# Phase hand-overs around the output and down projections: placement of the gate SiLU, gate product, last hidden product and table loads, with per-bank PSUM waits

A Trainium2 kernel in raw Bass, reviewed for correctness before it was run.

## The reference

~~~python
import jax, jax.numpy as jnp
from jax import lax
import numpy as np
D_MODEL = 2048
BATCH = 1
SEQ = 256
DEPTH = 1
GRID_W = 64
CTX_LEN = 256
N_MIXERS = 3
CHUNK = 64
EPS = 1e-6
GATE_CLIP = 30.0
FFN_HIDDEN = -(-8 * D_MODEL // (3 * 256)) * 256
HG_DK = 128
HG_HEADS = D_MODEL // HG_DK
HG_KEY_W = HG_HEADS * HG_DK
HG_DV = D_MODEL // HG_HEADS
HG_VAL_W = HG_HEADS * HG_DV
GLA_HEADS = 4
GLA_KEY_W = D_MODEL // 2
GLA_VAL_W = D_MODEL
GLA_DK = GLA_KEY_W // GLA_HEADS
GLA_DV = GLA_VAL_W // GLA_HEADS
GLA_GATE_RANK = 16
GLA_GATE_NORM = 16.0
DN_DK = 128
DN_DV = 128
DN_QK_HEADS = D_MODEL // 128
DN_V_HEADS = 2 * DN_QK_HEADS
DN_KEY_W = DN_QK_HEADS * DN_DK
DN_VAL_W = DN_V_HEADS * DN_DV
DN_QKV_W = 2 * DN_KEY_W + DN_VAL_W
CONV_K = 5
N_HG = (DEPTH + N_MIXERS - 1) // N_MIXERS
N_GLA = (DEPTH + N_MIXERS - 2) // N_MIXERS
N_DN = DEPTH // N_MIXERS
kernel_name = "hybrid_bidir_hgrn2_gla_deltanet_dit"
def _rms_norm(t, w):
    tf = t.astype(jnp.float32)
    y = tf * lax.rsqrt(jnp.mean(tf * tf, axis=-1, keepdims=True) + EPS)
    return (y * w.astype(jnp.float32)).astype(t.dtype)
def _modulate(t, shift, scale):
    return t * (1.0 + scale) + shift
def _l2norm(t):
    return t * lax.rsqrt(jnp.sum(t * t, axis=-1, keepdims=True) + EPS)
def _heads(t, n):
    return jnp.swapaxes(t.reshape(t.shape[:-1] + (n, t.shape[-1] // n)), -3, -2)
def _merge_heads(t):
    t = jnp.swapaxes(t, -3, -2)
    return t.reshape(t.shape[:-2] + (-1,))
def _two_way(fwd, bwd):
    return jnp.stack([fwd, jnp.flip(bwd, axis=-2)])
def _join_ways(o):
    return o[0] + jnp.flip(o[1], axis=-2)
def _split_chunks(t):
    t = t.reshape(t.shape[:-2] + (t.shape[-2] // CHUNK, CHUNK, t.shape[-1]))
    return jnp.moveaxis(t, -3, 0)
def _merge_chunks(t):
    t = jnp.moveaxis(t, 0, -3)
    return t.reshape(t.shape[:-3] + (-1, t.shape[-1]))
def _masked_exp(mask, rel):
    return jnp.where(mask, jnp.exp(jnp.where(mask, rel, 0.0)), 0.0)
def gla_chunk_scan(q, k, v, log_g, s0):
    tri = jnp.tril(jnp.ones((CHUNK, CHUNK), dtype=bool))[:, :, None]
    def step(s, blk):
        qc, kc, vc, gc = blk
        b = jnp.cumsum(gc, axis=-2)
        dec = _masked_exp(tri, b[..., :, None, :] - b[..., None, :, :])
        scores = jnp.einsum('...td,...sd,...tsd->...ts', qc, kc, dec)
        o = (jnp.einsum('...ts,...sv->...tv', scores, vc)
             + jnp.einsum('...td,...dv->...tv', qc * jnp.exp(b), s))
        b_end = b[..., -1, :]
        s_new = (jnp.exp(b_end)[..., :, None] * s
                 + jnp.einsum('...sd,...sv->...dv', kc * jnp.exp(b_end[..., None, :] - b), vc))
        return s_new, o
    s_fin, o = lax.scan(step, s0, tuple(_split_chunks(t) for t in (q, k, v, log_g)))
    return _merge_chunks(o), s_fin
def delta_chunk_scan(q, k, v, beta, log_a, s0):
    strict = jnp.tril(jnp.ones((CHUNK, CHUNK), dtype=bool), -1)
    incl = jnp.tril(jnp.ones((CHUNK, CHUNK), dtype=bool))
    eye = jnp.eye(CHUNK, dtype=jnp.float32)
    dv = v.shape[-1]
    def step(s, blk):
        qc, kc, vc, bc, gc = blk
        g = jnp.cumsum(gc[..., 0], axis=-1)
        rel = g[..., :, None] - g[..., None, :]
        dec_strict = _masked_exp(strict, rel)
        dec_incl = _masked_exp(incl, rel)
        lower = bc * jnp.einsum('...td,...sd->...ts', kc, kc) * dec_strict
        eg = jnp.exp(g)[..., None]
        rhs = jnp.concatenate([bc * vc, bc * eg * kc], axis=-1)
        sol = lax.linalg.triangular_solve(eye + lower, rhs, left_side=True, lower=True,
                                          unit_diagonal=True)
        w = sol[..., :dv] - jnp.einsum('...tk,...kv->...tv', sol[..., dv:], s)
        qk = jnp.einsum('...td,...sd->...ts', qc, kc) * dec_incl
        o = eg * jnp.einsum('...tk,...kv->...tv', qc, s) + jnp.einsum('...ts,...sv->...tv', qk, w)
        s_new = (jnp.exp(g[..., -1])[..., None, None] * s
                 + jnp.einsum('...sk,...sv->...kv', kc * jnp.exp(g[..., -1:] - g)[..., None], w))
        return s_new, o
    s_fin, o = lax.scan(step, s0, tuple(_split_chunks(t) for t in (q, k, v, beta, log_a)))
    return _merge_chunks(o), s_fin
def _gated_out(o, gate, o_norm, w_o):
    o = _merge_heads(_rms_norm(o, o_norm)).astype(gate.dtype)
    return (o * jax.nn.silu(gate)) @ w_o
def _short_conv(t, w, on_grid):
    b, n, ch = t.shape
    if on_grid:
        rows = n // GRID_W
        t = t.reshape(b * rows, GRID_W, ch)
    y = lax.conv_general_dilated(t, w.astype(t.dtype)[:, None, :], (1,),
                                 [(CONV_K // 2, CONV_K // 2)],
                                 dimension_numbers=('NWC', 'WIO', 'NWC'),
                                 feature_group_count=ch)
    return y.reshape(b, n, ch)
def hgrn2_mixer(a_ctx, a_lat, lb, w_in, w_f, o_norm, w_o, ctx_out):
    f32 = jnp.float32
    def prep(a):
        q, v, g = jnp.split(a @ w_in, [HG_KEY_W, HG_KEY_W + HG_VAL_W], axis=-1)
        z = jnp.einsum('bld,wdk->wblk', a, w_f).astype(f32)
        z = jnp.clip(z, -GATE_CLIP, GATE_CLIP)
        log_f = jax.nn.log_sigmoid(z) + jnp.log1p(lb * jnp.exp(-z))
        k = _heads((1.0 - lb) * jax.nn.sigmoid(-z), HG_HEADS)
        log_f = _heads(log_f, HG_HEADS)
        q = _heads(jax.nn.silu(q.astype(f32)), HG_HEADS) * (HG_DK ** -0.5)
        v = _heads(v.astype(f32), HG_HEADS)
        return (_two_way(q, q), _two_way(k[0], k[1]), _two_way(v, v),
                _two_way(log_f[0], log_f[1])), g
    in_c, g_c = prep(a_ctx)
    in_l, g_l = prep(a_lat)
    s0 = jnp.zeros((2, a_lat.shape[0], HG_HEADS, HG_DK, HG_DV), f32)
    o_c, s_c = gla_chunk_scan(*in_c, s0)
    o_l, _ = gla_chunk_scan(*in_l, s_c)
    y_lat = _gated_out(_join_ways(o_l), g_l, o_norm, w_o)
    y_ctx = _gated_out(_join_ways(o_c), g_c, o_norm, w_o) if ctx_out else None
    return y_ctx, y_lat
def gla_mixer(a_ctx, a_lat, w_in, w_g1, w_g2, b_g, o_norm, w_o, ctx_out):
    f32 = jnp.float32
    def prep(a):
        q, k, v, r = jnp.split(a @ w_in, [GLA_KEY_W, 2 * GLA_KEY_W, 2 * GLA_KEY_W + GLA_VAL_W],
                               axis=-1)
        low = jnp.einsum('bld,wdr->wblr', a, w_g1)
        gl = jnp.einsum('wblr,wrk->wblk', low, w_g2) + b_g[:, None, None, :]
        log_a = _heads(jax.nn.log_sigmoid(gl.astype(f32)) / GLA_GATE_NORM, GLA_HEADS)
        q = _heads(q.astype(f32), GLA_HEADS) * (GLA_DK ** -0.5)
        k = _heads(k.astype(f32), GLA_HEADS)
        v = _heads(v.astype(f32), GLA_HEADS)
        return (_two_way(q, q), _two_way(k, k), _two_way(v, v),
                _two_way(log_a[0], log_a[1])), r
    in_c, r_c = prep(a_ctx)
    in_l, r_l = prep(a_lat)
    s0 = jnp.zeros((2, a_lat.shape[0], GLA_HEADS, GLA_DK, GLA_DV), f32)
    o_c, s_c = gla_chunk_scan(*in_c, s0)
    o_l, _ = gla_chunk_scan(*in_l, s_c)
    y_lat = _gated_out(_join_ways(o_l), r_l, o_norm, w_o)
    y_ctx = _gated_out(_join_ways(o_c), r_c, o_norm, w_o) if ctx_out else None
    return y_ctx, y_lat
def gated_deltanet_mixer(a_ctx, a_lat, w_in, conv_w, w_b, w_a, a_log, dt_bias, o_norm, w_o,
                         ctx_out):
    f32 = jnp.float32
    rep = DN_V_HEADS // DN_QK_HEADS
    def prep(a, on_grid):
        qkv, z = jnp.split(a @ w_in, [DN_QKV_W], axis=-1)
        qkv = jax.nn.silu(_short_conv(qkv, conv_w, on_grid)).astype(f32)
        q, k, v = jnp.split(qkv, [DN_KEY_W, 2 * DN_KEY_W], axis=-1)
        q = jnp.repeat(_l2norm(_heads(q, DN_QK_HEADS)), rep, axis=-3) * (DN_DK ** -0.5)
        k = jnp.repeat(_l2norm(_heads(k, DN_QK_HEADS)), rep, axis=-3)
        v = _heads(v, DN_V_HEADS)
        beta = jax.nn.sigmoid(jnp.einsum('bld,wdh->wblh', a, w_b).astype(f32))
        dt = jax.nn.softplus(jnp.einsum('bld,wdh->wblh', a, w_a).astype(f32)
                             + dt_bias.astype(f32)[:, None, None, :])
        log_decay = -jnp.exp(a_log.astype(f32))[:, None, None, :] * dt
        beta = jnp.swapaxes(beta, -1, -2)[..., None]
        log_decay = jnp.swapaxes(log_decay, -1, -2)[..., None]
        return (_two_way(q, q), _two_way(k, k), _two_way(v, v),
                _two_way(beta[0], beta[1]), _two_way(log_decay[0], log_decay[1])), z
    in_c, z_c = prep(a_ctx, False)
    in_l, z_l = prep(a_lat, True)
    s0 = jnp.zeros((2, a_lat.shape[0], DN_V_HEADS, DN_DK, DN_DV), f32)
    o_c, s_c = delta_chunk_scan(*in_c, s0)
    o_l, _ = delta_chunk_scan(*in_l, s_c)
    y_lat = _gated_out(_join_ways(o_l), z_l, o_norm, w_o)
    y_ctx = _gated_out(_join_ways(o_c), z_c, o_norm, w_o) if ctx_out else None
    return y_ctx, y_lat
def _swiglu(t, w_gate, w_up, w_down):
    return (jax.nn.silu(t @ w_gate) * (t @ w_up)) @ w_down
def setup_inputs(seed: int = 0) -> dict:
    key = jax.random.key(seed)
    ks = iter(jax.random.split(key, 40))
    f32 = jnp.float32
    def nrm(shape, fan_in=1, scale=1.0):
        return jax.random.normal(next(ks), shape, f32) * (scale * fan_in ** -0.5)
    def gain(shape):
        return 1.0 + 0.02 * jax.random.normal(next(ks), shape, f32)
    dt = jnp.exp(jax.random.uniform(next(ks), (N_DN, 2, DN_V_HEADS), f32,
                                    minval=np.log(1e-3), maxval=np.log(1e-1)))
    return {
        "x": nrm((BATCH, SEQ, D_MODEL)),
        "c": nrm((BATCH, D_MODEL)),
        "ctx": nrm((BATCH, CTX_LEN, D_MODEL)),
        "c_ctx": nrm((D_MODEL,)),
        "w_ada": nrm((DEPTH, D_MODEL, 6 * D_MODEL), D_MODEL, 0.5),
        "b_ada": nrm((DEPTH, 6 * D_MODEL), 1, 0.01),
        "norm_mix": gain((DEPTH, D_MODEL)),
        "norm_ffn": gain((DEPTH, D_MODEL)),
        "hg_lb_logits": nrm((DEPTH, HG_KEY_W), 1, 0.5),
        "hg_w_in": nrm((N_HG, D_MODEL, HG_KEY_W + 2 * HG_VAL_W), D_MODEL),
        "hg_w_f": nrm((N_HG, 2, D_MODEL, HG_KEY_W), D_MODEL),
        "hg_o_norm": gain((N_HG, HG_DV)),
        "hg_w_o": nrm((N_HG, HG_VAL_W, D_MODEL), HG_VAL_W),
        "gla_w_in": nrm((N_GLA, D_MODEL, 2 * GLA_KEY_W + 2 * GLA_VAL_W), D_MODEL),
        "gla_w_g1": nrm((N_GLA, 2, D_MODEL, GLA_GATE_RANK), D_MODEL),
        "gla_w_g2": nrm((N_GLA, 2, GLA_GATE_RANK, GLA_KEY_W), GLA_GATE_RANK),
        "gla_b_g": nrm((N_GLA, 2, GLA_KEY_W), 1, 0.1),
        "gla_o_norm": gain((N_GLA, GLA_DV)),
        "gla_w_o": nrm((N_GLA, GLA_VAL_W, D_MODEL), GLA_VAL_W),
        "dn_w_in": nrm((N_DN, D_MODEL, DN_QKV_W + DN_VAL_W), D_MODEL),
        "dn_conv": nrm((N_DN, CONV_K, DN_QKV_W), CONV_K),
        "dn_w_b": nrm((N_DN, 2, D_MODEL, DN_V_HEADS), D_MODEL),
        "dn_w_a": nrm((N_DN, 2, D_MODEL, DN_V_HEADS), D_MODEL),
        "dn_a_log": jnp.log(jax.random.uniform(next(ks), (N_DN, 2, DN_V_HEADS), f32,
                                               minval=1.0, maxval=16.0)),
        "dn_dt_bias": dt + jnp.log(-jnp.expm1(-dt)),
        "dn_o_norm": gain((N_DN, DN_DV)),
        "dn_w_o": nrm((N_DN, DN_VAL_W, D_MODEL), DN_VAL_W),
        "ffn_w_gate": nrm((DEPTH, D_MODEL, FFN_HIDDEN), D_MODEL),
        "ffn_w_up": nrm((DEPTH, D_MODEL, FFN_HIDDEN), D_MODEL),
        "ffn_w_down": nrm((DEPTH, FFN_HIDDEN, D_MODEL), FFN_HIDDEN),
        "final_norm": gain((D_MODEL,)),
    }
def reference(x, c, ctx, c_ctx, w_ada, b_ada, norm_mix, norm_ffn, hg_lb_logits, hg_w_in, hg_w_f,
              hg_o_norm, hg_w_o, gla_w_in, gla_w_g1, gla_w_g2, gla_b_g, gla_o_norm, gla_w_o,
              dn_w_in, dn_conv, dn_w_b, dn_w_a, dn_a_log, dn_dt_bias, dn_o_norm, dn_w_o,
              ffn_w_gate, ffn_w_up, ffn_w_down, final_norm):
    p = jax.nn.softmax(hg_lb_logits.astype(jnp.float32), axis=0)
    lower_bounds = jnp.cumsum(p, axis=0) - p[0]
    s_lat = jax.nn.silu(c)[:, None, :]
    s_ctx = jax.nn.silu(c_ctx)
    h_lat, h_ctx = x, ctx
    for i in range(DEPTH):
        keep_ctx = i < DEPTH - 1
        m_lat = jnp.split(s_lat @ w_ada[i] + b_ada[i], 6, axis=-1)
        m_ctx = jnp.split(s_ctx @ w_ada[i] + b_ada[i], 6, axis=-1)
        a_lat = _modulate(_rms_norm(h_lat, norm_mix[i]), m_lat[0], m_lat[1])
        a_ctx = _modulate(_rms_norm(h_ctx, norm_mix[i]), m_ctx[0], m_ctx[1])
        kind, j = i % N_MIXERS, i // N_MIXERS
        if kind == 0:
            y_ctx, y_lat = hgrn2_mixer(a_ctx, a_lat, lower_bounds[i], hg_w_in[j], hg_w_f[j],
                                       hg_o_norm[j], hg_w_o[j], keep_ctx)
        elif kind == 1:
            y_ctx, y_lat = gla_mixer(a_ctx, a_lat, gla_w_in[j], gla_w_g1[j], gla_w_g2[j],
                                     gla_b_g[j], gla_o_norm[j], gla_w_o[j], keep_ctx)
        else:
            y_ctx, y_lat = gated_deltanet_mixer(a_ctx, a_lat, dn_w_in[j], dn_conv[j], dn_w_b[j],
                                                dn_w_a[j], dn_a_log[j], dn_dt_bias[j],
                                                dn_o_norm[j], dn_w_o[j], keep_ctx)
        h_lat = h_lat + m_lat[2] * y_lat
        h_lat = h_lat + m_lat[5] * _swiglu(
            _modulate(_rms_norm(h_lat, norm_ffn[i]), m_lat[3], m_lat[4]),
            ffn_w_gate[i], ffn_w_up[i], ffn_w_down[i])
        if keep_ctx:
            h_ctx = h_ctx + m_ctx[2] * y_ctx
            h_ctx = h_ctx + m_ctx[5] * _swiglu(
                _modulate(_rms_norm(h_ctx, norm_ffn[i]), m_ctx[3], m_ctx[4]),
                ffn_w_gate[i], ffn_w_up[i], ffn_w_down[i])
    return _rms_norm(h_lat, final_norm)
_drawn_inputs = setup_inputs
def setup_inputs(seed=0):
    import zlib
    import numpy as np
    out = dict(_drawn_inputs(seed))
    spreads = {}
    factors = {'ctx': 8.0,
     'c_ctx': 8.0,
     'b_ada': 4.989,
     'norm_mix': 8.0,
     'norm_ffn': 21.368,
     'hg_w_f': 3.543,
     'hg_o_norm': 8.0,
     'final_norm': 7.656}
    for name, (base, spread) in spreads.items():
        noise = np.random.default_rng([zlib.crc32(name.encode()), seed]).standard_normal(out[name].shape)
        drawn = base * np.exp(spread * noise) if base else spread * noise
        out[name] = __import__('jax').numpy.asarray(drawn.astype(out[name].dtype))
    for name, factor in factors.items():
        out[name] = (out[name] * factor).astype(out[name].dtype)
    return out
~~~

## The kernel before

This version passed the check below.

Parts that the change does not touch are left out, as marked.

~~~python
from contextlib import ExitStack
import numpy as np
import concourse.bass as bass
from concourse import mybir
F32 = mybir.dt.float32
F32R = mybir.dt.float32r
U32 = mybir.dt.uint32
ALU = mybir.AluOpType
ACT = mybir.ActivationFunctionType
EXP_LN = "natural_log_exp_and_others"
P = 128
D = 2048
T = 256
TT = 2 * T
KD = D // P
HEADS = 16
PAIRS = HEADS // 2
GROUPS = PAIRS // 2
HALVES = [64, 32, 16, 8, 4, 2, 1]
NL = len(HALVES)
FF = 5632
KF = FF // P
FG = FF // 512
EPS = 1e-6
CLIP = 30.0
QSCALE = float(P) ** -0.5
CW = 1024
RAW = 4
SPL = 2
BODY = 32
C_B = KD * 4
C_G = C_B + GROUPS * BODY
C_WO = C_G + 4 * 8
C_FF = C_WO + KD * 2
C_DN = C_FF + FG * 16
CHUNKS = C_DN + KF * 2
PADA = 8 * KD
R_NMIX, R_NFFN, R_FIN, R_LB, R_C, R_CCTX, R_ONORM = 0, 16, 32, 48, 64, 80, 96
VROWS = 97
# ... lines 40 to 43 left out
def tasks_tail(p):
    out = []
    for s, head, stretched in ((-11, HEADS - 4, False), (-3, HEADS - 3, False), (5, HEADS - 2, True), (14, HEADS - 1, True)):
        for j in range(13):
            at = s + (6 * j) // 5 if stretched else s + j
# ... lines 49 to 51 left out
def positions():
    for g in range(GROUPS):
        for p in range(BODY):
            kind = "Z" if p % 16 >= 8 else "VQ"
            tasks = [(j, 4 * g + off) for j, off in tasks_at(p) if 4 * g + off >= 0]
            yield C_B + g * BODY + p, kind, 2 * g + p // 16, p % 8, tasks
    for p in range(32):
        yield C_G + p, "G", p // 8, p % 8, tasks_tail(p)
def build(nc, x, c, ctx, c_ctx, w_ada, b_ada, norm_mix, norm_ffn, lb_logits, w_in, w_f, o_norm, w_o,
# ... lines 61 to 71 left out
    with stack:
        def sb(name, shape, dt=F32):
            return stack.enter_context(nc.sbuf_tensor(name, shape, dt))
        def sem(name):
            return stack.enter_context(nc.semaphore(name))
# ... lines 77 to 82 left out
        xin = arena[:, 0:4 * D].rearrange("p (t d) -> p t d", t=4)
        h1 = arena[:, 0:KF * T].rearrange("p (k t) -> p k t", k=KF)
        outb = arena[:, 0:2 * D].rearrange("p (t d) -> p t d", t=2)
        pair = [arena[:, b * 6144:(b + 1) * 6144] for b in range(2)]
# ... lines 87 to 134 left out
        xdram = nc.dram_tensor("x_features", [P, KD * T], F32, kind="Internal").ap()
        bank = [stack.enter_context(nc.psum_tensor(f"bank{i}", [P, 512], F32)) for i in range(4)]
        score = stack.enter_context(nc.psum_tensor("score", [P, 2, 512], F32))
        mx = stack.enter_context(nc.psum_tensor("mx", [P, 512], F32))
        ob = stack.enter_context(nc.psum_tensor("ob", [P, 512], F32))
# ... lines 140 to 162 left out
        s_lo = sem("lo_ready")
        s_used = sem("chunk_used")
        s_aw = [sem(f"aw_in{i}") for i in range(2)]
        s_az = sem("ada_cleared")
# ... lines 167 to 197 left out
        s_or = sem("outputs_rstd")
        s_on = sem("outputs_normed")
        s_gev = sem("gate_evacuated")
        s_y = sem("y_gated")
        s_yh = sem("y_hi")
# ... lines 203 to 207 left out
        s_hm = sem("h_mean_square")
        s_hr = sem("h_rstd")
        s_ht = sem("h_scaled")
        s_fa = sem("ffn_in")
        s_fg = sem("ffn_gate")
        s_fgs = sem("ffn_gate_silu")
        s_fh = sem("ffn_hidden")
        s_dn = sem("down_summed")
        s_fo = sem("final_h")
# ... lines 217 to 227 left out
        def _(sp):
# ... lines 229 to 242 left out
            def load(ck):
# ... lines 244 to 251 left out
                elif ck < C_G:
# ... lines 253 to 259 left out
                    sp.dma_start(d3[:, :, 256:512], b[:, kk:kk + 2, cb:cb + 256]).then_inc(s_raw[slot], 16)
                elif ck < C_WO:
                    u, r = divmod(ck - C_G, 8)
                    d3 = dst.rearrange("p (k n) -> p k n", k=2)
                    col = 2 * D + u * 512
                    two(slot, d3, win[:, 2 * r:2 * r + 2, col:col + 512])
                elif ck < C_FF:
                    k, half = divmod(ck - C_WO, 2)
                    two(slot, dst, wo[k, :, half * CW:(half + 1) * CW])
                elif ck < C_DN:
                    u, r = divmod(ck - C_FF, 8)
                    d3 = dst.rearrange("p (k n) -> p k n", k=2)
                    two(slot, d3, wgu[u % 2][:, 2 * r:2 * r + 2, (u // 2) * 512:(u // 2) * 512 + 512])
                else:
                    k, half = divmod(ck - C_DN, 2)
                    two(slot, dst, wdn[k, :, half * CW:(half + 1) * CW])
            for ck in range(CHUNKS):
                load(ck)
# ... lines 278 to 281 left out
                if 0 <= i < PADA:
# ... lines 283 to 285 left out
                    sp.dma_start(aw[:, i % 2, :], wada[k, :, 2 * D + e * CW:2 * D + (e + 1) * CW]).then_inc(s_aw[i % 2], 16)
                if ck == C_WO:
                    sp.wait_ge(s_on, HEADS)
                    sp.wait_ge(s_xs, 16)
                    sp.dma_start(xres, xdram.rearrange("p (k t) -> p k t", k=KD)).then_inc(s_xb, 16)
            for i in range(4):
                sp.wait_ge(s_fe, i + 1)
                sp.wait_ge(s_feo, i + 1)
                half = slice(i % 2 * CW, (i % 2 + 1) * CW)
                sp.dma_start(orows[i // 2][:, half], outb[:, i // 2, half]).then_inc(s_out, 16)
            sp.wait_ge(s_out, 64)
        @block.gpsimd
# ... lines 298 to 319 left out
        def _(act):
            def hi(ck):
                act.wait_ge(s_raw[ck % RAW], 32 * (ck // RAW + 1))
                if ck >= SPL:
                    act.wait_ge(s_used, ck - SPL + 1)
                act.activation(whi[:, ck % SPL, :], raw[:, ck % RAW, :], ACT.Copy).then_inc(s_hi, 1)
            act.wait_ge(s_vec, 1)
            act.activation(cs[:, :, 0], vec[:, R_C:R_C + KD], ACT.Silu)
            act.activation(cs[:, :, 1], vec[:, R_CCTX:R_CCTX + KD], ACT.Silu).then_inc(s_cs, 1)
            act.preload_act_table_set(EXP_LN)
            act.wait_ge(s_cs, 1)
            act.wait_ge(s_lb, 1)
# ... lines 332 to 337 left out
            def mod_rows(q):
                act.wait_ge(s_used, KD * (q + 1))
                if q:
                    act.wait_ge(s_at, q)
# ... lines 342 to 372 left out
            UNITS = ((0, 0), (1, 0), (0, 1), (1, 1))
            def gate_exps(pr, i):
                d, h = UNITS[i]
                b = pr % 2
                K = keyq[b][:, h, 2 * d, :]
# ... lines 378 to 388 left out
            def gate_sigmoid(pr, i):
                d, h = UNITS[i]
                K = keyq[pr % 2][:, h, 2 * d, :]
                act.wait_ge(s_zy, 2 * (4 * pr + i) + 1)
                act.activation(K, K, ACT.Exp, scale=-1.0).then_inc(s_zk, 1)
            def queries(pr):
                b = pr % 2
                act.wait_ge(s_used, C_B + 16 * pr + 8)
                if pr >= 2:
                    act.wait_ge(s_sc, 4 * (2 * pr - 2))
                    act.wait_ge(s_xm, 2 * pr - 2)
                    act.wait_ge(s_em, 2 * pr - 2)
                act.activation(keyq[b][:, :, 1, T:TT], bank[2][:, :].rearrange("p (h t) -> p h t", h=2),
                               ACT.Silu).then_inc(s_qev, 1)
                act.preload_act_table_set(EXP_LN)
            def scan(j, n):
                m = n % 2
# ... lines 406 to 423 left out
                if j == 2:
                    act.wait_ge(s_sub, 2 * n + 1)
                    act.activation(eseq[:, :, 0:3 * T], eseq[:, :, 0:3 * T], ACT.Exp).then_inc(s_el, 1)
                if j == 3:
                    act.wait_ge(s_sub, 2 * n + 2)
                    act.activation(eseq[:, :, 3 * T:NL * T], eseq[:, :, 3 * T:NL * T], ACT.Exp).then_inc(s_el, 1)
                if j == 7:
                    for d in range(2):
                        act.wait_ge(s_tr, 2 * n + d + 1)
                        act.activation(kt[:, d, :, :], (mx, ob)[d][:, 0:384].rearrange("p (j t) -> p j t", j=3),
                                       ACT.Copy).then_inc(s_kt, 1)
                if j == 8:
                    act.wait_ge(s_st, n + 1)
                    act.activation(state[:, 0, :, :], mx[:, 0:256].rearrange("p (d v) -> p d v", d=2),
                                   ACT.Copy).then_inc(s_s1, 1)
                if j == 10:
                    act.wait_ge(s_o, n + 1)
                    act.activation(osq, ob[:, 0:T], ACT.Square).then_inc(s_osq, 1)
                if j == 11:
                    act.wait_ge(s_om, n + 1)
                    if n:
                        act.wait_ge(s_on, n)
                    act.activation(rstd[:, 0:T], mx[:, 0:T], ACT.Ln, bias=eps[:, :], scale=1.0 / P).then_inc(s_ol, 1)
                    act.wait_ge(s_ol, n + 1)
                    act.activation(rstd[:, 0:T], rstd[:, 0:T], ACT.Exp, scale=-0.5).then_inc(s_or, 1)
            def gate_silu(u):
                act.wait_ge(s_used, C_G + 8 * (u + 1))
                for i in range(2):
                    if u:
                        act.wait_ge(s_y, 2 * u)
                    else:
                        act.wait_ge(s_zy, 8 * PAIRS)
                    act.activation(zt[:, i, 0, :], bank[2 * (u % 2) + i][:, :], ACT.Silu).then_inc(s_gev, 1)
                act.preload_act_table_set(EXP_LN)
            for ck, kind, u, r, tasks in positions():
                if ck > C_B + KD // 2:
                    hi(ck)
                p = ck % 16
                z = C_B + 16 <= ck < C_G + 16
                if z and 1 <= p < 5:
                    gate_exps((ck - C_B) // 16 - 1, p - 1)
                if kind == "G" and r == 0 and u:
                    gate_silu(u - 1)
                for j, n in tasks:
                    scan(j, n)
                if z and 2 <= p < 6:
                    gate_sigmoid((ck - C_B) // 16 - 1, p - 2)
                if C_B + KD // 2 < ck <= C_B + PADA + 2:
                    ada_product(ck - C_B - 3)
                if kind == "Z" and r == 0:
                    queries(u)
            gate_silu(3)
            for k in range(KD):
                act.wait_ge(s_y, 2 * (k // 4) + (k % 4) // 2 + 1)
                if k >= 2:
                    act.wait_ge(s_used, C_WO + 2 * (k - 1))
                else:
                    act.wait_ge(s_used, C_WO)
                act.activation(yhi[:, k % 2, :], oT[:, k, :], ACT.Copy).then_inc(s_yh, 1)
                hi(C_WO + 2 * k)
                hi(C_WO + 2 * k + 1)
            hi(C_FF)
            for n, k in enumerate(LAST_BANK_FIRST):
                act.wait_ge(s_h, n + 1)
                if n >= 2:
                    act.wait_ge(s_hm, n - 1)
                act.activation(sq[:, n % 2, 0:T], hT[:, k, :], ACT.Square).then_inc(s_hq, 1)
            act.wait_ge(s_hm, KD)
            act.activation(rstd[:, 0:T], ob[:, 0:T], ACT.Ln, bias=eps[:, :], scale=1.0 / D).then_inc(s_hr, 1)
            act.wait_ge(s_hr, 1)
            act.activation(rstd[:, 0:T], rstd[:, 0:T], ACT.Exp, scale=-0.5).then_inc(s_hr, 1)
            act.wait_ge(s_av, 8)
            for k in range(KD):
                act.wait_ge(s_ht, k + 1)
                act.activation(ahi[:, k, 0:T], scaled(k), ACT.Identity, bias=mod[:, 3, k:k + 1]).then_inc(s_ah, 1)
                if k % 2 == 1:
                    hi(C_FF + k // 2 + 1)
            for u in range(2 * FG):
                for r in range(8):
                    ck = C_FF + 8 * u + r
                    if ck > C_FF + KD // 2:
                        hi(ck)
                    if r == 0 and u % 2 == 1:
                        j = u // 2
                        act.wait_ge(s_used, C_FF + 8 * u)
                        if j:
                            act.wait_ge(s_fh, 2 * j)
                        for i in range(2):
                            act.activation(sq[:, i, :], bank[i][:, :], ACT.Silu).then_inc(s_fgs, 1)
            act.preload_act_table_set(EXP_LN)
            for k in range(KF):
                act.wait_ge(s_fh, 2 * (k // 4) + (k % 4) // 2 + 1)
                if k >= 2:
                    act.wait_ge(s_used, C_DN + 2 * (k - 1))
                else:
                    act.wait_ge(s_used, C_FF)
                act.activation(yhi[:, k % 2, :], h1[:, k, :], ACT.Copy).then_inc(s_yh, 1)
                hi(C_DN + 2 * k)
                hi(C_DN + 2 * k + 1)
            for n, k in enumerate(SECOND_BANK_FIRST):
                act.wait_ge(s_fo, n + 1)
                if n >= 2:
                    act.wait_ge(s_fm, n - 1)
                act.activation(sq[:, n % 2, 0:T], hT[:, k, :], ACT.Square).then_inc(s_fq, 1)
            act.wait_ge(s_fm, KD)
            act.activation(fsum, bank[1][0:1, 0:T], ACT.Copy).then_inc(s_fe1, 1)
            act.wait_ge(s_fm, KD + 1)
            act.activation(rcol[:, 0, :], bank[1][:, T:T + 2], ACT.Ln, bias=eps[:, :], scale=1.0 / D).then_inc(s_fr, 1)
            act.wait_ge(s_fr, 1)
            act.activation(rcol[:, 1, :], rcol[:, 0, :], ACT.Exp, scale=-0.5).then_inc(s_fr, 1)
            act.wait_ge(s_fr, 2)
            for i in range(1, 8, 2):
                act.wait_ge(s_ft, i + 1)
                act.activation(outb[:, i // 4, (i % 4) * 512:(i % 4 + 1) * 512], all8[2 + i % 6], ACT.Copy,
                               scale=rcol[:, 1, i // 4:i // 4 + 1]).then_inc(s_feo, 1)
        def hidden(dve, j):
            dve.wait_ge(s_used, C_FF + 16 * (j + 1))
            for i in range(2):
                dve.wait_ge(s_fgs, 2 * j + i + 1)
                k = 4 * j + 2 * i
                dve.tensor_tensor(h1[:, k:k + 2, :], sq[:, i, :].rearrange("p (k t) -> p k t", k=2),
                                  bank[2 + i][:, :].rearrange("p (k t) -> p k t", k=2), ALU.mult).then_inc(s_fh, 1)
        @block.vector
        def _(dve):
            def lo(ck):
                dve.wait_ge(s_hi, ck + 1)
                dve.tensor_tensor(wlo[:, ck % SPL, :], raw[:, ck % RAW, :], whi[:, ck % SPL, :].bitcast(F32),
                                  ALU.subtract).then_inc(s_lo, 1)
            dve.memset(ones[:, :], 1.0)
            dve.memset(eps[:, :], EPS).then_inc(s_one, 1)
            dve.wait_ge(s_vecT, 1)
            dve.tensor_copy(vec[:, :], mx[:, 0:VROWS]).then_inc(s_vec, 1)
            dve.tensor_copy(bias[:, :], mx[:, 128:224]).then_inc(s_vec, 1)
# ... lines 557 to 621 left out
            UNITS = ((0, 0), (1, 0), (0, 1), (1, 1))
            def clip_gates(pr):
                dve.wait_ge(s_used, C_B + 16 * (pr + 1))
                if pr >= 2:
                    dve.wait_ge(s_cum, 2 * pr - 2)
# ... lines 627 to 629 left out
            def log_gates(pr, i):
# ... lines 631 to 633 left out
                G, K = gates[b][:, h, d, :], keyq[b][:, h, 2 * d, :]
# ... lines 635 to 639 left out
            def keys(pr, i):
                d, h = UNITS[i]
                K = keyq[pr % 2][:, h, 2 * d, :]
                dve.wait_ge(s_zk, 4 * pr + i + 1)
                dve.tensor_scalar(K, K, oml[:, 2 * pr + h:2 * pr + h + 1], None, ALU.mult).then_inc(s_k, 1)
            def values(pr):
                dve.wait_ge(s_used, C_B + 16 * pr + 8)
                if pr >= 2:
                    dve.wait_ge(s_o, 2 * pr - 2)
# ... lines 649 to 651 left out
            def scale_queries(pr):
                dve.wait_ge(s_qev, pr + 1)
                Q = keyq[pr % 2][:, :, 1, T:TT]
# ... lines 655 to 697 left out
            def scan(j, n):
                b, hh, m = (n // 2) % 2, n % 2, n % 2
                G, KQ = gates[b], keyq[b]
# ... lines 701 to 749 left out
                    dve.wait_ge(s_s1, n + 1)
                    for d in range(2):
                        last = dve.scalar_tensor_tensor(out=state[:, 1, d, :], in0=state[:, 0, d, :],
                                                        scalar=etot[:, m, d:d + 1],
                                                        in1=mx[:, 256 + d * P:384 + d * P], op0=ALU.mult, op1=ALU.add)
                    last.then_inc(s_s2, 1)
                if j == 12:
                    dve.wait_ge(s_or, n + 1)
                    dve.scalar_tensor_tensor(out=oT[:, n, :], in0=ob[:, 0:T], scalar=vec[:, R_ONORM:R_ONORM + 1],
                                             in1=rstd[:, 0:T], op0=ALU.mult, op1=ALU.mult).then_inc(s_on, 1)
            def gate_outputs(u):
                for i in range(2):
                    dve.wait_ge(s_gev, 2 * u + i + 1)
                    dve.wait_ge(s_on, 4 * u + 2 * i + 2)
                    v = oT[:, 4 * u + 2 * i:4 * u + 2 * i + 2, :]
                    dve.tensor_tensor(v, v, zt[:, i, 0, :].rearrange("p (k t) -> p k t", k=2), ALU.mult).then_inc(s_y, 1)
            def add_modulation(e):
                dve.wait_ge(s_ap, e + 1)
                v = mod[:, 2 + e // 2, (e % 2) * 8:(e % 2) * 8 + 8]
                o = 2 * KD + 8 * e
                dve.tensor_tensor(v, bank[3][:, 0:8], bias[:, o:o + 8], ALU.add).then_inc(s_av, 1)
            for ck, kind, u, r, tasks in positions():
                if ck > C_B + KD // 2:
                    lo(ck)
                if kind == "Z" and r == 1:
                    scale_queries(u)
                p = ck % 16
                if 2 <= p < 7 and C_B + 16 <= ck < C_G + 7:
                    pr = (ck - C_B) // 16 - 1
                    if p <= 5:
                        log_gates(pr, p - 2)
                    if p >= 3:
                        keys(pr, p - 3)
                if kind == "G" and r == 1 and u:
                    gate_outputs(u - 1)
                if ada_at(ck) is not None:
                    add_modulation(ada_at(ck))
                for j, n in tasks:
                    scan(j, n)
                if kind == "Z" and r == 0:
                    values(u)
                if p == 0 and C_B + 16 <= ck <= C_G:
                    clip_gates((ck - C_B) // 16 - 1)
            gate_outputs(3)
            for k in range(KD):
                dve.wait_ge(s_yh, k + 1)
                dve.wait_ge(s_y, 2 * (k // 4) + (k % 4) // 2 + 1)
                dve.tensor_tensor(ylo[:, k % 2, :], oT[:, k, :], yhi[:, k % 2, :].bitcast(F32), ALU.subtract).then_inc(s_yl, 1)
                lo(C_WO + 2 * k)
                lo(C_WO + 2 * k + 1)
            dve.wait_ge(s_av, 8)
            dve.scalar_tensor_tensor(out=sclf[:, :], in0=mod[:, 4, :], scalar=1.0, in1=vec[:, R_NFFN:R_NFFN + KD],
                                     op0=ALU.add, op1=ALU.mult).then_inc(s_mod, 1)
            dve.wait_ge(s_used, C_FF)
            dve.wait_ge(s_xb, 16)
            for k in LAST_BANK_FIRST:
                dve.scalar_tensor_tensor(out=hT[:, k, :], in0=all8[k // 2][:, (k % 2) * T:(k % 2) * T + T],
                                         scalar=mod[:, 2, k:k + 1], in1=xres[:, k, :], op0=ALU.mult,
                                         op1=ALU.add).then_inc(s_h, 1)
            lo(C_FF)
            dve.wait_ge(s_hr, 2)
            dve.wait_ge(s_mod, 7)
            dve.wait_ge(s_h, KD)
            def f_lo(k):
                dve.wait_ge(s_ah, 2 * KD + k + 1)
                dve.scalar_tensor_tensor(out=alo[:, k, 0:T], in0=scaled(k), scalar=mod[:, 3, k:k + 1],
                                         in1=ahi[:, k, 0:T].bitcast(F32), op0=ALU.add, op1=ALU.subtract).then_inc(s_al, 1)
            def scale_h(k):
                if k >= 4:
                    dve.wait_ge(s_al, 2 * KD + k - 3)
                dve.scalar_tensor_tensor(out=scaled(k), in0=hT[:, k, :], scalar=sclf[:, k:k + 1], in1=rstd[:, 0:T],
                                         op0=ALU.mult, op1=ALU.mult).then_inc(s_ht, 1)
            scale_h(0)
            scale_h(1)
            for k in range(KD):
                if k + 2 < KD:
                    scale_h(k + 2)
                f_lo(k)
                if k % 2 == 1:
                    lo(C_FF + k // 2 + 1)
            for u in range(2 * FG):
                for r in range(8):
                    ck = C_FF + 8 * u + r
                    if ck > C_FF + KD // 2:
                        lo(ck)
                    if r == 0 and u % 2 == 0 and u:
                        hidden(dve, u // 2 - 1)
            hidden(dve, FG - 1)
            for k in range(KF):
                dve.wait_ge(s_yh, KD + k + 1)
                dve.wait_ge(s_fh, 2 * (k // 4) + (k % 4) // 2 + 1)
                dve.tensor_tensor(ylo[:, k % 2, :], h1[:, k, :], yhi[:, k % 2, :].bitcast(F32), ALU.subtract).then_inc(s_yl, 1)
                lo(C_DN + 2 * k)
                lo(C_DN + 2 * k + 1)
            dve.wait_ge(s_used, CHUNKS)
            for k in SECOND_BANK_FIRST:
                dve.scalar_tensor_tensor(out=hT[:, k, :], in0=all8[k // 2][:, (k % 2) * T:(k % 2) * T + T],
                                         scalar=mod[:, 5, k:k + 1], in1=hT[:, k, :], op0=ALU.mult,
                                         op1=ALU.add).then_inc(s_fo, 1)
            for n, k in enumerate(SECOND_BANK_FIRST):
                dve.wait_ge(s_fq, n + 1)
                dve.wait_ge(s_fo, n + 1)
                dve.tensor_scalar(hT[:, k, :], hT[:, k, :], vec[:, R_FIN + k:R_FIN + k + 1], None,
                                  ALU.mult).then_inc(s_fs, 1)
            dve.wait_ge(s_fr, 2)
            for i in range(0, 8, 2):
                dve.wait_ge(s_ft, i + 1)
                dve.tensor_scalar(outb[:, i // 4, (i % 4) * 512:(i % 4 + 1) * 512], all8[2 + i % 6],
                                  rcol[:, 1, i // 4:i // 4 + 1], None, ALU.mult).then_inc(s_fe, 1)
        def mean_square(pe, k):
            pe.wait_ge(s_one, 1)
            pe.wait_ge(s_sq, k + 1)
            pe.matmul(bank[3][:, :], ones[:, :], sq[:, k % 2, :], start=(k == 0), stop=(k == KD - 1)).then_inc(s_ms, 1)
        def mod_sum(pe, ck):
            q, k = divmod(ck, KD)
            pe.wait_ge(s_lo, ck + 1)
            if ck == 0:
                pe.wait_ge(s_c4, 2)
            if q >= 2 and k == 0:
                pe.wait_ge(s_ar, 2 * (q - 1))
            cc = cs4[:, k, :, :].rearrange("p s i -> p (s i)")
            for i in range(2):
                pe.matmul(abank(q, i), cc, whi[:, ck % SPL, i * 512:(i + 1) * 512], start=(k == 0), stop=False)
                last = pe.matmul(abank(q, i), cc, wlo[:, ck % SPL, i * 512:(i + 1) * 512], start=False, stop=(k == KD - 1))
            last.then_inc(s_used, 1)
        def turn_rows(pe, q):
            pe.wait_ge(s_ar, 2 * (q + 1))
# ... lines 877 to 883 left out
        def _(pe):
# ... lines 885 to 908 left out
            def three(dst, w, wl, ah, al, start, stop):
                pe.matmul(dst, w, ah, start=start, stop=False, skip_group_check=True)
                pe.matmul(dst, w, al, start=False, stop=False, skip_group_check=True)
                return pe.matmul(dst, wl, ah, start=False, stop=stop, skip_group_check=True)
            def chunk(ck, kind, r, u=0, between=()):
                s = ck % SPL
                for a in range(2):
# ... lines 916 to 921 left out
                    first, end = k == 0, k == KD - 1
                    if ck < C_B + 8 and kind == "VQ":
                        pe.wait_ge(s_al, 2 * (k + 1))
                    if kind == "FF" and u == 0:
                        pe.wait_ge(s_al, 2 * KD + k + 1)
                    if kind == "VQ":
                        for t in (0, 1, None, 2, 3):
                            if t is None:
# ... lines 930 to 934 left out
                                          ahi[:, k, T:TT], alo[:, k, T:TT], first and f == 0, end)
                                continue
                            if first and u and t % 2 == 0:
                                pe.wait_ge(s_zc, 4 * (u - 1) + 1 + t)
                            dst = bank[t // 2][:, (t % 2) * T:(t % 2 + 1) * T]
                            o = slice(512 * a, 512 * a + 256)
                            tk = slice(t * P, (t + 1) * P)
                            st = first and t % 2 == 0
                            pe.matmul(dst, ahi[:, k, tk], whi[:, s, o], start=st, stop=False, skip_group_check=True)
                            pe.matmul(dst, ahi[:, k, tk], wlo[:, s, o], start=False, stop=False, skip_group_check=True)
                            last = pe.matmul(dst, alo[:, k, tk], whi[:, s, o], start=False, stop=end, skip_group_check=True)
                    elif kind == "Z":
                        for f in (3, 0, 1, 2):
                            if first and f == 3:
                                if u:
                                    pe.wait_ge(s_zc, 4 * u)
                                    pe.wait_ge(s_av, u)
                            if first and f < 2:
                                pe.wait_ge(s_vev, 2 * u + f + 1)
                            if first and f == 2:
                                pe.wait_ge(s_qev, u + 1)
                            o = slice(512 * a + f * P, 512 * a + (f + 1) * P)
                            last = three(bank[f][:, :], whi[:, s, o], wlo[:, s, o], ahi[:, k, :], alo[:, k, :], first, end)
                    else:
                        tk = slice(T, TT) if kind == "G" else slice(0, T)
                        bb = 2 * (u % 2)
                        for f in range(4):
                            if kind == "G" and u == 0 and first and f % 2 == 0:
                                pe.wait_ge(s_zc, 4 * (PAIRS - 1) + 1 + f)
                            o = slice(512 * a + f * P, 512 * a + (f + 1) * P)
                            last = three(bank[bb + f // 2][:, (f % 2) * T:(f % 2 + 1) * T], whi[:, s, o], wlo[:, s, o],
                                         ahi[:, k, tk], alo[:, k, tk], first and f % 2 == 0, end)
                last.then_inc(s_used, 1)
            def wide(ck, i, half, k_end):
                s = ck % SPL
                for f in range(8):
                    ft = 8 * half + f
                    o = slice(f * P, (f + 1) * P)
                    last = three(all8[ft // 2][:, (ft % 2) * T:(ft % 2 + 1) * T], whi[:, s, o], wlo[:, s, o],
                                 yhi[:, i % 2, :], ylo[:, i % 2, :], i == 0 and ft % 2 == 0, i == k_end)
                last.then_inc(s_used, 1)
            def scan(j, n):
                b, hh = (n // 2) % 2, n % 2
                KQ = keyq[b]
                V = vals[b][:, :, hh * P:(hh + 1) * P]
                if j == 6:
                    pe.wait_ge(s_xm, n + 1)
                    for d in range(2):
                        if n:
                            pe.wait_ge(s_on, n)
                        for i in range(3):
                            last = pe.transpose((mx, ob)[d][:, i * P:(i + 1) * P], xs[:, d, i, :], ident[:, :])
                        last.then_inc(s_tr, 1)
                if j == 7:
                    pe.wait_ge(s_kt, 2 * n + 2)
                    pe.wait_ge(s_vev, 2 * (n // 2) + 2)
                    for d in range(2):
                        for t in range(2):
                            pe.matmul(mx[:, d * P:(d + 1) * P], kt[:, d, t, :], V[:, t, :], start=(t == 0), stop=(t == 1))
                    for d in range(2):
                        last = pe.matmul(mx[:, 256 + d * P:384 + d * P], kt[:, d, 2, :], V[:, 2 + d, :], start=True, stop=True)
                    last.then_inc(s_st, 1)
                if 5 <= j <= 8:
                    d, t = divmod(j - 5, 2)
                    pe.wait_ge(s_em, n + 1)
                    if n or j > 5:
                        pe.wait_ge(s_pl, (4 * n + j - 5) * NL)
                    for li in range(NL):
                        e = ebuf[:, d, li, t * P:(t + 1) * P]
                        last = pe.matmul(score[:, li // 4, (li % 4) * P:(li % 4 + 1) * P], e, e, start=True, stop=True)
                    if d == 0:
                        last = pe.matmul(score[:, 1, 3 * P:4 * P], ksum[:, t * P:(t + 1) * P],
                                         KQ[:, hh, 1, T + t * P:T + (t + 1) * P], start=True, stop=True)
                    last.then_inc(s_sc, 1)
                if j == 9:
                    pe.wait_ge(s_pl, (4 * n + 4) * NL)
                    pe.wait_ge(s_s2, n + 1)
                    for t in range(2):
                        o = ob[:, t * P:(t + 1) * P]
                        pe.matmul(o, V[:, 2 + t, :], pT[:, t, :], start=True, stop=False)
                        pe.matmul(o, state[:, t, 0, :], xi[:, 0, t * P:(t + 1) * P], start=False, stop=False)
                        last = pe.matmul(o, state[:, 1 - t, 1, :], xi[:, 1, t * P:(t + 1) * P], start=False, stop=True)
                    last.then_inc(s_o, 1)
                if j == 10:
                    pe.wait_ge(s_osq, n + 1)
                    pe.matmul(mx[:, 0:T], ones[:, :], osq, start=True, stop=True).then_inc(s_om, 1)
            def sum_modulation(e):
                pe.wait_ge(s_ac, KD * (e + 1))
                pe.wait_ge(s_zc, 4 * (e + 1))
                for f in range(8):
                    last = pe.matmul(bank[3][:, f:f + 1], aacc[:, f * P:(f + 1) * P], ones[:, 0:1], start=True, stop=True)
                last.then_inc(s_ap, 1)
            for ck, kind, u, r, tasks in positions():
                if kind == "G" and r == 0:
                    if u == 1:
                        pe.wait_ge(s_zc, 4 * PAIRS)
                    elif u >= 2:
                        pe.wait_ge(s_gev, 2 * (u - 1))
                    if u == 1:
                        pe.wait_ge(s_av, 8)
                pe.wait_ge(s_lo, ck + 1)
                chunk(ck, kind, r, u, tasks)
            pe.wait_ge(s_on, HEADS)
            pe.wait_ge(s_gev, 8)
            for k in range(KD):
                pe.wait_ge(s_yl, k + 1)
                for half in range(2):
                    ck = C_WO + 2 * k + half
                    pe.wait_ge(s_lo, ck + 1)
                    wide(ck, k, half, KD - 1)
            for k in range(KD):
                pe.wait_ge(s_hq, k + 1)
                if k == 0:
                    pe.wait_ge(s_h, 2)
                pe.matmul(ob[:, 0:T], ones[:, :], sq[:, k % 2, 0:T], start=(k == 0), stop=(k == KD - 1)).then_inc(s_hm, 1)
            for u in range(2 * FG):
                j = u // 2
                if j:
                    if u % 2 == 0:
                        pe.wait_ge(s_fgs, 2 * j)
                    else:
                        pe.wait_ge(s_fh, 2 * j)
                for r in range(8):
                    ck = C_FF + 8 * u + r
                    pe.wait_ge(s_lo, ck + 1)
                    chunk(ck, "FF", r, u)
            pe.wait_ge(s_fh, 2 * FG)
            pe.wait_ge(s_hr, 1)
            for k in range(KF):
                pe.wait_ge(s_yl, KD + k + 1)
                for half in range(2):
                    ck = C_DN + 2 * k + half
                    pe.wait_ge(s_lo, ck + 1)
                    wide(ck, k, half, KF - 1)
            for k in range(KD):
                pe.wait_ge(s_fq, k + 1)
                if k == 0:
                    pe.wait_ge(s_fo, 2)
                pe.matmul(bank[1][0:1, 0:T], ones[:, 0:1], sq[:, k % 2, 0:T], start=(k == 0),
                          stop=(k == KD - 1)).then_inc(s_fm, 1)
            pe.wait_ge(s_fe1, 1)
            for t in range(2):
                last = pe.transpose(bank[1][:, T + t:T + t + 1], fsum[:, t * P:(t + 1) * P], ident[0:1, 0:1])
            last.then_inc(s_fm, 1)
            pe.wait_ge(s_fo, KD)
            for t in range(2):
                for q in range(4):
                    i = 4 * t + q
                    if i >= 6:
                        pe.wait_ge(s_fe if i % 2 == 0 else s_feo, 1)
                    pe.wait_ge(s_fs, 4 * (q + 1))
                    for f in range(4):
                        k = 4 * q + f
                        last = pe.transpose(all8[2 + i % 6][:, f * P:(f + 1) * P], hT[:, k, t * P:(t + 1) * P], ident[:, :])
                    last.then_inc(s_ft, 1)
def sum_at(ck):
    e, p = divmod(ck - C_B, 16)
    return e - 1 if p == 2 and 1 <= e <= 8 and ck < C_G + 16 else None
def ada_at(ck):
    e, p = divmod(ck - C_B, 16)
    return e - 1 if p == 3 and 1 <= e <= 8 and ck < C_G + 16 else None
LAST_BANK_FIRST = [14, 15] + list(range(14))
SECOND_BANK_FIRST = [2, 3, 0, 1] + list(range(4, KD))
def shape_constants():
    ident = np.eye(P, dtype=np.float32)
    keep = np.ones((P, TT), np.float32)
    keep[:, ::P] = 0.0
# ... lines 1102 to 1111 left out
_INS = ["x", "c", "ctx", "c_ctx", "w_ada", "b_ada", "norm_mix", "norm_ffn", "hg_lb_logits", "hg_w_in", "hg_w_f",
        "hg_o_norm", "hg_w_o", "ffn_w_gate", "ffn_w_up", "ffn_w_down", "final_norm"]
def kernel(**inputs):
# ... lines 1115 to 1123 left out
    for name, a in named:
        arrays[f"in_{name}_dram"] = a
        args.append(nc.dram_tensor(f"in_{name}_dram", a.shape, _mybir.dt.from_np(a.dtype), kind="ExternalInput").ap())
    args.append(nc.dram_tensor("out_0_dram", (1, T, D), _mybir.dt.float32, kind="ExternalOutput").ap())
# ... lines 1128 to 1131 left out
~~~

## The change

The change removes tensor-engine stalls where the gate phase meets the output projection and where the FFN meets the down projection. Instead of waiting for every PSUM bank before the first wide matmul, `wide` waits for each bank just before its first write. The last gate SiLU, gate product and hidden product move behind the first split operands, so the next projection's first chunk is prepared sooner. The other gate SiLUs and products move two chunks later, where their inputs are already finished, and `EXP_LN` table loads move to after the copy loops.

~~~diff
--- before.py
+++ after.py
@@ -453,17 +453,18 @@
                         act.wait_ge(s_y, 2 * u)
                     else:
                         act.wait_ge(s_zy, 8 * PAIRS)
                     act.activation(zt[:, i, 0, :], bank[2 * (u % 2) + i][:, :], ACT.Silu).then_inc(s_gev, 1)
-                act.preload_act_table_set(EXP_LN)
+                if u < 3:
+                    act.preload_act_table_set(EXP_LN)
             for ck, kind, u, r, tasks in positions():
                 if ck > C_B + KD // 2:
                     hi(ck)
                 p = ck % 16
                 z = C_B + 16 <= ck < C_G + 16
                 if z and 1 <= p < 5:
                     gate_exps((ck - C_B) // 16 - 1, p - 1)
-                if kind == "G" and r == 0 and u:
+                if kind == "G" and r == 2 and u:
                     gate_silu(u - 1)
                 for j, n in tasks:
                     scan(j, n)
                 if z and 2 <= p < 6:
@@ -471,18 +472,20 @@
                 if C_B + KD // 2 < ck <= C_B + PADA + 2:
                     ada_product(ck - C_B - 3)
                 if kind == "Z" and r == 0:
                     queries(u)
-            gate_silu(3)
             for k in range(KD):
                 act.wait_ge(s_y, 2 * (k // 4) + (k % 4) // 2 + 1)
                 if k >= 2:
                     act.wait_ge(s_used, C_WO + 2 * (k - 1))
                 else:
-                    act.wait_ge(s_used, C_WO)
+                    act.wait_ge(s_used, C_WO - 7)
                 act.activation(yhi[:, k % 2, :], oT[:, k, :], ACT.Copy).then_inc(s_yh, 1)
                 hi(C_WO + 2 * k)
+                if k == 0:
+                    gate_silu(3)
                 hi(C_WO + 2 * k + 1)
+            act.preload_act_table_set(EXP_LN)
             hi(C_FF)
             for n, k in enumerate(LAST_BANK_FIRST):
                 act.wait_ge(s_h, n + 1)
                 if n >= 2:
@@ -509,9 +512,8 @@
                         if j:
                             act.wait_ge(s_fh, 2 * j)
                         for i in range(2):
                             act.activation(sq[:, i, :], bank[i][:, :], ACT.Silu).then_inc(s_fgs, 1)
-            act.preload_act_table_set(EXP_LN)
             for k in range(KF):
                 act.wait_ge(s_fh, 2 * (k // 4) + (k % 4) // 2 + 1)
                 if k >= 2:
                     act.wait_ge(s_used, C_DN + 2 * (k - 1))
@@ -519,8 +521,9 @@
                     act.wait_ge(s_used, C_FF)
                 act.activation(yhi[:, k % 2, :], h1[:, k, :], ACT.Copy).then_inc(s_yh, 1)
                 hi(C_DN + 2 * k)
                 hi(C_DN + 2 * k + 1)
+            act.preload_act_table_set(EXP_LN)
             for n, k in enumerate(SECOND_BANK_FIRST):
                 act.wait_ge(s_fo, n + 1)
                 if n >= 2:
                     act.wait_ge(s_fm, n - 1)
@@ -779,9 +782,9 @@
                     if p <= 5:
                         log_gates(pr, p - 2)
                     if p >= 3:
                         keys(pr, p - 3)
-                if kind == "G" and r == 1 and u:
+                if kind == "G" and r == 3 and u:
                     gate_outputs(u - 1)
                 if ada_at(ck) is not None:
                     add_modulation(ada_at(ck))
                 for j, n in tasks:
@@ -789,10 +792,11 @@
                 if kind == "Z" and r == 0:
                     values(u)
                 if p == 0 and C_B + 16 <= ck <= C_G:
                     clip_gates((ck - C_B) // 16 - 1)
-            gate_outputs(3)
             for k in range(KD):
+                if k == 1:
+                    gate_outputs(3)
                 dve.wait_ge(s_yh, k + 1)
                 dve.wait_ge(s_y, 2 * (k // 4) + (k % 4) // 2 + 1)
                 dve.tensor_tensor(ylo[:, k % 2, :], oT[:, k, :], yhi[:, k % 2, :].bitcast(F32), ALU.subtract).then_inc(s_yl, 1)
                 lo(C_WO + 2 * k)
@@ -833,10 +837,11 @@
                     if ck > C_FF + KD // 2:
                         lo(ck)
                     if r == 0 and u % 2 == 0 and u:
                         hidden(dve, u // 2 - 1)
-            hidden(dve, FG - 1)
             for k in range(KF):
+                if k == 1:
+                    hidden(dve, FG - 1)
                 dve.wait_ge(s_yh, KD + k + 1)
                 dve.wait_ge(s_fh, 2 * (k // 4) + (k % 4) // 2 + 1)
                 dve.tensor_tensor(ylo[:, k % 2, :], h1[:, k, :], yhi[:, k % 2, :].bitcast(F32), ALU.subtract).then_inc(s_yl, 1)
                 lo(C_DN + 2 * k)
@@ -964,12 +969,14 @@
                             o = slice(512 * a + f * P, 512 * a + (f + 1) * P)
                             last = three(bank[bb + f // 2][:, (f % 2) * T:(f % 2 + 1) * T], whi[:, s, o], wlo[:, s, o],
                                          ahi[:, k, tk], alo[:, k, tk], first and f % 2 == 0, end)
                 last.then_inc(s_used, 1)
-            def wide(ck, i, half, k_end):
+            def wide(ck, i, half, k_end, frees):
                 s = ck % SPL
                 for f in range(8):
                     ft = 8 * half + f
+                    if i == 0 and ft in frees:
+                        pe.wait_ge(*frees[ft])
                     o = slice(f * P, (f + 1) * P)
                     last = three(all8[ft // 2][:, (ft % 2) * T:(ft % 2 + 1) * T], whi[:, s, o], wlo[:, s, o],
                                  yhi[:, i % 2, :], ylo[:, i % 2, :], i == 0 and ft % 2 == 0, i == k_end)
                 last.then_inc(s_used, 1)
@@ -1033,16 +1040,14 @@
                     if u == 1:
                         pe.wait_ge(s_av, 8)
                 pe.wait_ge(s_lo, ck + 1)
                 chunk(ck, kind, r, u, tasks)
-            pe.wait_ge(s_on, HEADS)
-            pe.wait_ge(s_gev, 8)
             for k in range(KD):
                 pe.wait_ge(s_yl, k + 1)
                 for half in range(2):
                     ck = C_WO + 2 * k + half
                     pe.wait_ge(s_lo, ck + 1)
-                    wide(ck, k, half, KD - 1)
+                    wide(ck, k, half, KD - 1, {0: (s_gev, 6), 4: (s_gev, 7), 6: (s_gev, 8), 8: (s_on, HEADS)})
             for k in range(KD):
                 pe.wait_ge(s_hq, k + 1)
                 if k == 0:
                     pe.wait_ge(s_h, 2)
@@ -1057,16 +1062,14 @@
                 for r in range(8):
                     ck = C_FF + 8 * u + r
                     pe.wait_ge(s_lo, ck + 1)
                     chunk(ck, "FF", r, u)
-            pe.wait_ge(s_fh, 2 * FG)
-            pe.wait_ge(s_hr, 1)
             for k in range(KF):
                 pe.wait_ge(s_yl, KD + k + 1)
                 for half in range(2):
                     ck = C_DN + 2 * k + half
                     pe.wait_ge(s_lo, ck + 1)
-                    wide(ck, k, half, KF - 1)
+                    wide(ck, k, half, KF - 1, {0: (s_fgs, 2 * FG), 4: (s_fh, 2 * FG - 1), 6: (s_fh, 2 * FG), 8: (s_hr, 1)})
             for k in range(KD):
                 pe.wait_ge(s_fq, k + 1)
                 if k == 0:
                     pe.wait_ge(s_fo, 2)
~~~

## The check

The check is the build for the chip, then a run in the instruction-level simulator with its race detector on. The run must end, and the outputs must be finite and agree with the reference within bounds. The ways it can end:

A. it passes
B. a data race: two accesses to the same memory (SBUF, PSUM or DRAM) that nothing orders, a PSUM bank conflict among them
C. a semaphore race: a wait that different increments can meet, or an increment or clear that is not ordered with a wait and can change what the wait sees
D. deadlock or hang: instructions wait on each other for ever, whether the build finds the cycle, the simulator stops, or the run times out
E. NaN or inf turns up in an output or on the way
F. wrong values: finite, but they differ from the reference by more than the check allows
G. a read of memory that was never written or still holds another tile's data, or an access out of bounds
H. the build refuses the kernel: no space, an operand or instruction that the hardware rules do not allow, or a check of the builder such as low-precision accumulation
I. the chip stops the program with an error

## The review, before the run

Constants: C_B=64, C_G=192, C_WO=224, C_FF=256, C_DN=432, CHUNKS=520. Only PE raises `s_used`, once per chunk.

**PSUM banks at the output projection.** `wide` visits ft 0..15 over two chunks, two ft per bank.
- Banks 0 and 1 (ft 0–3) were last filled by gate unit 2 and read by `gate_silu(2)`. Its increments bring `s_gev` to 6, and ft 0 waits for 6.
- Banks 2 and 3 belong to unit 3, giving `s_gev` 7 and 8. These are awaited at ft 4 and ft 6.
- ft 8–15 use score, `mx` and `ob`. PE's own j=9 waited for `s_pl`. The Ln read of `mx` and the final read of `ob` precede `s_on`=16, awaited at ft 8.
- A start flag clears only its own bank (the Trainium skill, "PSUM — Partial Sum Buffer"), so opening bank 0 while ACT reads bank 2 is harmless.

**PSUM banks at the down projection.**
- Banks 0/1 are read by the last FFN SiLU (`s_fgs`=22).
- Bank 2 is read by `hidden(10)` i=0 (`s_fh`=21) and bank 3 by i=1 (`s_fh`=22).
- `ob` is read by Ln (`s_hr`≥1). Each wait stands before the matching ft.

**Deadlock, output projection.**
- ACT k=0 needs `s_y`≥1, then `hi(224)` needs `s_used`≥223. `gate_silu(3)` needs `s_used`≥224 and `s_y`≥6.
- DVE gives `s_y`=6 in `gate_outputs(2)` at unit 3, r=3, inside the positions loop.
- PE chunk 224 needs `s_yl`≥1 and `s_lo`≥225, which DVE supplies at k=0, then `s_gev` 8. ACT needs nothing from chunk 224 before that.
- DVE `lo(225)` waits for `hi(225)`, behind `gate_silu(3)`, which needs only gate chunks. `gate_outputs(3)` at k=1 finds `s_gev`=8 and `s_on`=16.
- ACT first needs `s_y`=7 at k=12.

**Deadlock, down projection.**
- `hidden(10)` at DVE k=1 needs `s_used`≥432 and `s_fgs`=22, both available without chunk 432.
- PE stops at ft 4 of chunk 432 until it runs. Before it in the down loop stand only the k=0 waits for `s_yh` and `s_fh`, the `ylo` split, `lo(432)` and `lo(433)`. `hi(433)` needs `s_used`≥432, so there is no cycle.
- ACT first needs `s_fh`=21 at k=40.

**Gate units.**
- `gate_silu(u-1)` at r=2 follows a `hi` that needs `s_used`≥C_G+8u+1, so its own wait is already met.
- PE unit u≥2 waits for `s_gev`≥2(u-1), produced at ACT unit u-1, r=2.
- `zt` reuse waits for `s_y`≥2u. `gate_outputs(u-1)` at r=3 sits behind `lo` of that position, which already implies the SiLU.
- `gate_outputs(2)` needs `s_on`≥12, while tail heads start at 12.

**Least trusted place: `act.wait_ge(s_used, C_WO - 7)`.** The storage of `yhi`/`ylo` is not shown, and the old wait was for all gate chunks.
- ACT has already run `hi(223)`, which waited for `s_used`≥222. Only chunks 222 and 223 can be in flight. Tail tasks end at p=28 (14+72//5), so these chunks contain no scan work.
- Their reads are k=12..15 of `ahi`/`alo` plus the weight splits. Only an overlap with those k would race.
- 217 means chunk p=24 is done. That is the last unit's r=0, which uses k=0,1, and it is also the position of head 15's j=9, the last read of `vals`. Both natural aliases, the upper half of `ahi`/`alo` k=0,1 or the tail of the arena beyond `h1`, are free by then.
- The down loop waits only for C_FF before reusing `yhi`, so `yhi` is outside what FF reads. `ylo` inherits the order through `s_yh`.

**Same-engine order.** `gate_outputs(3)` writes oT 12–15 while k=0 reads oT 0. `hidden(10)` writes h1 40–43 while k=0 reads h1 0. Later reads keep their `s_y`/`s_fh` waits. `sq` is rewritten only after `s_fo`.

**Tables.** All scans finish before `gate_silu(3)`. Only Copy runs before the moved preloads, and the Trainium skill ("ScalarE: Activation LUTs") puts copy in every set. Ln and Exp still follow a preload.

**Numerics, shapes, indices.** The operations and accumulation order are unchanged. The `frees` keys cover both halves, and the waits are limited to i=0.

Chances: A 88%, B 6%, C 0.5%, D 2%, E 0.5%, F 1%, G 0.5%, H 1%, I 0.5%.
Forecast: A.

## The result

The version passed the check.

## Which parts matter

Each of these was run through the same check:

- the change without its part at lines 475 to 513 (from `gate_silu(3)`) of the kernel before: passed the check
- the change without its part at lines 972 to 1038 (from `o = slice(f * P, (f + 1) * P)`) of the kernel before: failed with a data race ("PsumBankConflict: PSUM bank conflict (core 0): DVE READ(bank2) and the earlier PE WRITE(bank2) both use PSUM bank 2, partitions 0-31, and nothing orders them: the earlier instruction is PE instruction #10852 and engine DVE is only synchronized with PE instructions through #10834. Two engines may not access one 2048-byte PSUM bank within the same 32-partition quadrant at the same time, reads included and whether or not their bytes overlap (here partitions 0-127 on PE and 0-127 on DVE): the bank is one single-ported RAM per partition and the hardware does ")

## Why

**Banks at the down projection.** This is the place the runs decide. The old PE code stopped before the loop on `pe.wait_ge(s_fh, 2 * FG)`. The new code drops that wait and moves `hidden(dve, FG - 1)` behind DVE's first split, so chunk 432 can have both operands while banks 2 and 3 still hold the last up-projection result.

What orders them now is `if i == 0 and ft in frees: pe.wait_ge(*frees[ft])`, with 21 at ft 4 for bank 2 and 22 at ft 6 for bank 3. Of PE's progress, `hidden(10)` itself asks for no more than `s_used` ≥ 432, the end of the FFN chunks; its other wait, `s_fgs`, is on ACT.

The run without lines 972 to 1038 puts back the two up-front waits of the output projection and removes the waits inside `wide`. The down projection then has neither form. It failed with "DVE READ(bank2) and the earlier PE WRITE(bank2)", which fits `hidden(10)`, i=0, against ft 4 and 5 of chunk 432, the two that write bank 2.

**Banks at the output projection.** ft 0–3 wait for `s_gev` 6, ft 4 for 7, ft 6 for 8 and ft 8 for `s_on` 16. These match the readers: `gate_silu(2)` on banks 0 and 1, the two halves of `gate_silu(3)` on banks 2 and 3, and the last head's reads of `mx` and `ob`. Writing 6 at ft 4 would let PE enter bank 2 during the SiLU (not run).

**No cycle, ACT side.** In ACT's order `hi(224)` comes first, then `gate_silu(3)`, then `hi(225)`. `gate_silu(3)` needs `s_used` 224 and `s_y` 6, both from the gate phase. Placed after `hi(226)`, it would stand behind a wait for `s_used` 225. Chunk 224 could not give that, since it stops at ft 4 for `s_gev` 7 (not run).

**No cycle, DVE side.** `hidden(10)` at k=1 follows `lo(433)` and precedes `lo(434)`. At k=2 it would stand behind `lo(434)`, which needs `hi(434)`, which needs `s_used` 433. Chunk 432 would hold that back at ft 4 for `s_fh` 21, so k=1 is the last iteration at whose start the call can stand without that cycle (not run).

**`act.wait_ge(s_used, C_WO - 7)`.** ACT has already passed `hi(223)`, whose own wait is `s_used` ≥ 222. The value 217 is therefore already met, and the real relaxation is from 224 to 222.

**Table loads.** The run without lines 475 to 513 keeps `if u < 3` but has no preload between `gate_silu(3)` and the FFN norm's Ln. It passed, so the check does not depend on that preload.

**Not settled.** The storage of `yhi` and `ylo` is left out, so the passing run of the whole change, not the code shown, speaks against a harmful overlap with chunks 222 and 223. The run without lines 475 to 513 put the wait for 224 back, so it says nothing on this. Only the first conflict was reported, so no run shows whether the waits for bank 3 or `ob` are needed one by one. The output projection's own `frees` set was never removed without its replacement. The failing instruction numbers are not tied to a loop trip here.

## On a chip

The Trainium skill ("PSUM — Partial Sum Buffer") says a bank collision does not stall but raises an error and can return wrong data, so the per-bank waits carry the same weight on a chip. The skill ("ScalarE: Activation LUTs") says a function missing from the active table set gives wrong values without a fault and that a back-end pass normally inserts the load; nothing shown confirms this for the moved preloads on a chip. No timing is shown, so whether the stalls shrink is open.

## The review in hindsight

The forecast was right. The deciding step was pairing each `ft` with its bank's last reader and the exact count, for example "Bank 2 is read by `hidden(10)` i=0 (`s_fh`=21)". The run without the waits in `wide` failed on bank 2 between DVE and PE, as that pairing predicts. Placing `hidden(10)` between `lo(433)` and the next chunk's work also closed the deadlock question for the down projection.

One inference does not hold: "The down loop waits only for C_FF before reusing `yhi`, so `yhi` is outside what FF reads." ACT reaches that loop after `hi(431)`, which waits for `s_used` ≥ 430. Only chunks 430 and 431 could still be in flight, so the earlier version's pass with that wait shows at most that the first `yhi` write is clear of what those two chunks read, not of all that FF reads. The review had used the same reasoning correctly for `hi(223)`.

The discussion of what 217 frees was likewise unnecessary once 222 was known to hold. The storage lines are left out, so naming the place as least trusted was fair.

## What to carry to other kernels

When one up-front wait is split into waits per bank, pair every bank with its last access on each other engine and the exact semaphore count, and do so at every call site of the shared helper. Here, removing the helper's waits left the down projection uncovered, and the check reported a PSUM bank conflict. When work moves behind a later chunk's preparation, check in code order that nothing before it waits, directly or through another engine, on the matmuls that wait for it.
